# A change to a kernel

A Trainium2 kernel in raw Bass. Each change is traced through the code before it is run; then its result is given, and at the end why.

## The inputs

From the reference program:

~~~python
D_MODEL = 1024
BATCH = 1
SEQ = 512
DEPTH = 2
CHUNK = 64
N_MIXERS = 2
EPS = 1e-6
RET_HEADS = 4
RET_QK_DIM = D_MODEL // RET_HEADS
RET_V_DIM = 2 * D_MODEL // RET_HEADS
RET_QK_WIDTH = RET_HEADS * RET_QK_DIM
RET_WIDTH = RET_HEADS * RET_V_DIM
ROPE_BASE = 10000.0
ATT_HEADS = 16
ATT_HEAD_DIM = 2 * D_MODEL // ATT_HEADS
ATT_WIDTH = ATT_HEADS * ATT_HEAD_DIM
LEFT_CHUNKS = 8
BAND = (LEFT_CHUNKS + 1) * CHUNK
MAX_REL = 2 * CHUNK
N_RET_LAYERS = (DEPTH + 1) // 2
N_ATT_LAYERS = DEPTH // 2
DEPTH_2 = 1
D_MIX = 1024
GDN_HEADS = 4
GDN_HEAD_DIM = 128
GDN_WIDTH = 512
GDN_CONV = 4
GDN_CHUNK = 64
DSA_HEADS = 4
DSA_HEAD_DIM = 64
DSA_WIDTH = 256
DSA_Q_RANK = 256
DSA_KV_RANK = 128
IDX_HEADS = 4
IDX_DIM = 64
DSA_TOPK_MAX = 256
Q_BLOCK = 128
CONV_CH = 256
CONV_WIDTH = 31
MEM_LEN = 256
XA_HEADS = 4
XA_HEAD_DIM = 128
XA_WIDTH = 512
D_FF = 4 * D_MODEL
N_IN = 3 * GDN_WIDTH + GDN_WIDTH + 2 * GDN_HEADS + DSA_Q_RANK + DSA_KV_RANK + IDX_DIM + IDX_HEADS + 2 * CONV_CH
def setup_inputs(seed=0):
    out = dict(first_inputs(seed))
    for name, value in second_inputs(seed + 1).items():
        if name != "x":
            out[name + "_2"] = value
    return out
def setup_inputs(seed=0):
    import zlib
    import numpy as np
    out = dict(_drawn_inputs(seed))
    spreads = {}
    factors = {'att_q_g': 6.611,
     'att_k_g': 7.118,
     'norm_mix_2': 3.734,
     'gdn_norm_2': 8.0,
     'dsa_q_norm_2': 8.0,
     'dsa_k_norm_2': 8.0,
     'conv_dw_b_2': 6.028,
     'conv_ln_g_2': 28.724,
     'conv_ln_b_2': 22.474,
     'norm_mem_2': 8.0,
     'norm_cross_2': 8.0,
     'xa_q_norm_2': 8.0,
     'xa_k_norm_2': 8.0,
     'norm_mlp_2': 12.751}
    for name, (base, spread) in spreads.items():
        noise = np.random.default_rng([zlib.crc32(name.encode()), seed]).standard_normal(out[name].shape)
        drawn = base * np.exp(spread * noise) if base else spread * noise
        out[name] = __import__('jax').numpy.asarray(drawn.astype(out[name].dtype))
    for name, factor in factors.items():
        out[name] = (out[name] * factor).astype(out[name].dtype)
    return out
~~~

## The kernel

This version passes the check below. Parts that the changes do not touch are left out, as marked.

~~~python
from contextlib import ExitStack
import numpy as np
import concourse.bass as bass
from concourse import mybir
ALU = mybir.AluOpType
ACT = mybir.ActivationFunctionType
AX = mybir.AxisListType
F32 = mybir.dt.float32
F32R = mybir.dt.float32r
I32 = mybir.dt.int32
P = 128
D = 1024
S = 512
KT = D // P
NT = S // P
# ... lines 16 to 18 left out
RH, RQK, RV = 4, 256, 512
# ... lines 20 to 28 left out
RING = 4
# ... lines 30 to 64 left out
class Steps:
    def __init__(self, sem, known):
        self.sem, self.known, self.marks = sem, known, {}
        self.count, self.loop = BEFORE, None
    def done(self, name=None):
        self.count += 1
        if name is not None:
            self.marks[name] = (self.count, self.loop)
        return self.sem, 1
    def enter(self, loop, i, first=0):
        self.loop, self.start, self.i, self.first = loop, self.count, i, first
    def leave(self, turns):
        per = self.count - self.start
        self.marks["loop " + self.loop] = (per, self.start, self.first)
        self.count = self.start + turns * per
        self.loop = None
    def at(self, name, i=None):
        value, loop = self.known.get(name, (1, None))
        if loop is None:
            return self.sem, value
        per, start, first = self.known["loop " + loop]
        return self.sem, (i - first) * per + value
    def last(self):
        if self.loop is None:
            return self.sem, self.count
        per, start, first = self.known.get("loop " + self.loop, (0, 0, 0))
        return self.sem, (self.i - self.first) * per + self.count
    def after(self, name, turns):
        value, loop = self.known.get(name, (1, None))
        per, start, first = self.known.get("loop " + str(loop), (0, 0, 0))
        return self.sem, (turns - 1) * per + value
def build(nc, ins, out, known):
    ctx = ExitStack()
    with ctx:
        def sb(name, shape, dt=F32, where=ctx):
            return where.enter_context(nc.sbuf_tensor(name, shape, dt))
        def sem(name):
            return ctx.enter_context(nc.semaphore(name))
        small = sb("small", [P, NSMALL])
        const = sb("const", [P, NCONST])
        ones = sb("ones", [P, P])
        mod = sb("mod", [P, 2, 3, KT])
        gain = sb("gain", [P, 2, KT])
        cond = sb("cond", [P, 2, KT])
        sq = sb("sq", [P, 2, S])
        rs = sb("rs", [P, 3, 56])
        dg = sb("dg", [P, S])
# ... lines 112 to 126 left out
        ident = const[:, 0:P]
        def sm(name, a=0, n=None):
            c, w = SMALL[name]
            return small[:, c + a:c + a + (w if n is None else n)]
# ... lines 131 to 133 left out
        acc = [ctx.enter_context(nc.psum_tensor(f"acc{b}", [P, S], F32)) for b in range(2)]
        sc = [ctx.enter_context(nc.psum_tensor(f"sc{b}", [P, S], F32)) for b in range(2)]
        ob = [ctx.enter_context(nc.psum_tensor(f"ob{b}", [P, S], F32)) for b in range(2)]
        st = ctx.enter_context(nc.psum_tensor("st", [P, S], F32))
        bc = ctx.enter_context(nc.psum_tensor("bc", [P, S], F32))
        raw_full = [sem(f"raw_full{s}") for s in range(RING)]
        high_done = sem("high_done")
        split_done = sem("split_done")
        unit_used = sem("unit_used")
        slot_free = sem("slot_free")
        small_in, const_in, pos_in = sem("small_in"), sem("const_in"), sem("pos_in")
        x_in = [sem(f"x_in{t}") for t in range(NT)]
        decay_in, bias_in, mem_in = sem("decay_in"), [sem("bias_in0"), sem("bias_in1")], sem("mem_in")
        ada_in = [[sem(f"ada_in{n}{j}") for j in range(KT // 2)] for n in range(4)]
        gate_in = [sem(f"gate_in{k}") for k in range(KT)]
        small_w_in = sem("small_w_in")
        ada1_in = [sem("ada1_in0"), sem("ada1_in1")]
        out_done = sem("out_done")
        PE = Steps(sem("tensor_steps"), known.get("PE", {}))
        AC = Steps(sem("scalar_steps"), known.get("AC", {}))
# ... lines 154 to 159 stand in the diff
        def at(name, shape, offset, dt=F32):
            size = 4
            for n in shape[1:]:
                size *= n
            assert offset + size <= REGION, (name, offset + size)
            return nc.alloc_sbuf_tensor_at(name, shape, dt, offset=region + offset)
        KB = 1024
        Yh = at("Yh", [P, 16, S], 0, F32R)
# ... lines 168 to 174 stand in the diff
        ada_acc1 = at("ada_acc1", [P, 3 * D], W)
        ada_w1 = at("ada_w1", [P, 2, 3 * D], W + 12 * KB)
        q_ = at("ret_q", [P, 2, S], W)
        k_ = at("ret_k", [P, 2, S], W + 4 * KB)
# ... lines 179 to 258 left out
        kidx_in, levels_in, dsa_w_in = sem("kidx_in"), sem("levels_in"), sem("dsa_w_in")
# ... lines 260 to 287 left out
        U = {}
# ... lines 289 to 293 left out
        def rows(w, k0, k1, c0, n=P):
            return w[k0 * P:k1 * P, bass.ds(c0, n)].rearrange("(k p) n -> p k n", p=P)
        def product(e, bank, u, c, rhs_high, rhs_low, start=True, stop=True, k1=KT, inputs=None, late=None, hook=None):
# ... lines 297 to 311 left out
        def feat(e, bank, u, c, inputs=None):
            product(e, bank, u, c, lambda k: hh[:, k, :], lambda k: hl[:, k, :], inputs=inputs)
        def pair(e, u, c, inputs=None, free=None, high=None, low=None, hooks={}):
            high, low = (hh, hl) if high is None else (high, low)
            order = [(0, 0), (0, 1)]
            for k in range(KT):
                order += [(1, k)] + ([(0, k + 2)] if k + 2 < KT else [])
            for n, (b, k) in enumerate(order):
                s = (c + b) % RING
                if n in hooks:
                    hooks[n]()
                if k == 0:
                    e.wait_ge(split_done, u + b + 1)
                    if free is not None:
                        e.wait_ge(*free[b])
                if b == 0 and inputs is not None:
                    e.wait_ge(*V.at(f"{inputs}h{k}"))
                e.matmul(acc[b][:, :], wh[:, s, k, :], high[:, k, :], start=(k == 0), stop=False)
                e.matmul(acc[b][:, :], wh[:, s, k, :], low[:, k, :], start=False, stop=False)
                last = e.matmul(acc[b][:, :], wl[:, s, k, :], high[:, k, :], start=False, stop=(k == KT - 1))
                if k == KT - 1:
                    last.then_inc(unit_used, 1)
# ... lines 334 to 360 left out
        def step(e, ins, steps, name=None):
            ins.then_inc(*steps.done(name))
            e.wait_ge(*steps.last())
        def rsqrt(e, n, scale, name=None, c0=0):
# ... lines 365 to 402 left out
        def norm_vector(e, tag, g, bias=None, xin=None, normed=None, hhi=None, hlo=None, n=S):
            xin, normed, hhi, hlo = (xT, hn, hh, hl) if xin is None else (xin, normed, hhi, hlo)
# ... lines 405 to 429 left out
        def out_squares(e, tag, turns, tiles, before=None):
# ... lines 431 to 439 left out
        def add_squares(e, tag, b, i):
            e.wait_ge(*AC.at(f"{tag}sq{b}", i))
            e.wait_ge(*V.last())
            e.tensor_tensor(dg[:, :], dg[:, :], sq[:, b % 2, :], ALU.add).then_inc(*V.done(f"{tag}ss{b}"))
        def flat_high(e, tag, name, j, g):
            e.wait_ge(*V.at(f"{name}x{j}"))
            e.activation(hh[:, j, :], xT[:, j, :], ACT.Copy, scale=sm(g, j, 1)).then_inc(*AC.done(f"{tag}hi{j}"))
# ... lines 447 to 453 left out
        def out_tensor(e, tag, free, ready, gaps=None, between=None):
            c = U[tag]
            def turn(i):
                for half in range(2):
                    for b in range(2):
                        if half == 0:
                            e.wait_ge(*(free[b] if isinstance(i, int) and i == 0 else V.at(f"{tag}x{b}", i - 1)))
# ... lines 461 to 475 left out
        def out_vector(e, tag, gate, between=None, sums=True):
# ... lines 477 to 479 left out
            with e.Fori(0, KT // 2) as i:
# ... lines 481 to 494 left out
                V.leave(KT // 2)
        def gate_sum(e, k):
            if k == 0:
                step(e, e.tensor_scalar(ada_accg[:, :], ada_g0[:, 0, :], cond[:, 0, 0:1], None, ALU.mult), VG)
            else:
                step(e, e.scalar_tensor_tensor(out=ada_accg[:, :], in0=ada_g0[:, k, :], scalar=cond[:, 0, k:k + 1],
                                               in1=ada_accg[:, :], op0=ALU.mult, op1=ALU.add), VG, f"gate_sum{k}")
        def ada_columns(e, accum, n0, n1, name):
            for n in range(n0, n1):
                last = e.matmul(st[:, n:n + 1], accum[:, (n - n0) * P:(n - n0 + 1) * P], ones[:, 0:1], start=True, stop=True)
            last.then_inc(*PE.done(name))
        def count_from(e, steps):
            e.sem_inc(steps.sem, BEFORE)
        block = ctx.enter_context(nc.Block())
        @block.sync
        def _(e):
            def load(u, c, turn, src, k1=KT, n=P, col=0, k0=0):
                s = c % RING
                if c >= RING or not isinstance(turn, int):
                    e.wait_ge(split_done, u - RING + 1)
                e.dma_start(raw[:, s, k0:k1, col:col + n], src).then_inc(raw_full[s], 16)
            for t in range(NT):
                e.dma_start(x_tok[:, t, :], ins["x"][0, t * P:(t + 1) * P, :]).then_inc(x_in[t], 16)
            def load_ada0(n):
                part, k0 = ADA_PART[n]
                for j in range(KT // 2):
                    e.dma_start(ada_w0[n][:, 2 * j:2 * j + 2, :],
                                rows(ins["ada_w"][0], 2 * j, 2 * j + 2, part * D + k0 * P, S)).then_inc(ada_in[n][j], 16)
# ... lines 523 to 529 left out
            def load_ret(i, js):
                for j in js:
                    part, width, tile = columns_of[j]
                    c = U["ret"] + j
                    load(c + i * 12, c, i, rows(w, 0, KT, first[part] + i * width + tile * P))
            load_ret(0, range(2))
# ... lines 536 to 545 stand in the diff
                with e.Fori(0, KT // 2) as i:
                    for j in range(4):
                        c = U[name] + j
                        k0 = r0 + 8 * (j // 2)
                        load(c + i * 4, c, i, rows(w, k0, k0 + 8, (i * 2 + j % 2) * P))
            load_out("ret_out", ins["ret_w_out"][0])
            w1 = ins["att_w_in"][0]
            with e.Fori(0, AH // 2) as i:
# ... lines 554 to 565 left out
            def load_flat(name, w, k1, turns):
                with e.Fori(0, turns) as i:
# ... lines 568 to 580 left out
            for k0, k1 in PARTS:
                e.wait_ge(*AC.at(f"outc{k1 - 1}"))
                e.dma_start(out.rearrange("b (t p) d -> p (b t) d", p=P)[:, :, k0 * P:k1 * P],
                            x_tok[:, :, k0 * P:k1 * P]).then_inc(out_done, 16)
            e.wait_ge(out_done, 16 * len(PARTS))
        @block.gpsimd
        def _(e):
            def split(s, turn, k1=KT):
                u = turn * RING + s
                e.wait_ge(raw_full[s], turn * 16 + 16)
                if not isinstance(turn, int):
# ... lines 592 to 595 left out
                for k0 in range(0, k1, KT // 2):
                    low = e.tensor_tensor(wl[:, s, k0:k0 + KT // 2, :], raw[:, s, k0:k0 + KT // 2, :],
                                          wh[:, s, k0:k0 + KT // 2, :].bitcast(F32), ALU.subtract)
                low.then_inc(split_done, 1)
# ... lines 600 to 613 left out
            def split_low(u, half):
                s, k0 = u % RING, half * KT // 2
                e.wait_ge(high_done, u + 1)
                low = e.tensor_tensor(wl[:, s, k0:k0 + KT // 2, :], raw[:, s, k0:k0 + KT // 2, :],
                                      wh[:, s, k0:k0 + KT // 2, :].bitcast(F32), ALU.subtract)
                if half:
                    low.then_inc(split_done, 1)
            def add_taps(i):
                c = gcv[CONV_OF[i]][:, :]
                for k in range(1, GDN_TAPS):
                    e.wait_ge(*AC.at(f"g_tap{i}{k}"))
                    if k > 1:
                        e.wait_ge(*G.at(f"g_add{i}{k - 1}"))
                    e.tensor_tensor(c, c, gtap[k], ALU.add).then_inc(*G.done(f"g_add{i}{k}"))
# ... lines 628 to 636 left out
            for t in range(NT):
                e.wait_ge(*V.at(f"g_AT{t}"))
                step(e, e.tensor_tensor(gM0[t // 2][:, t % 2, :, :], gAT[:, t, :, :], every(glev[:, 0, :]), ALU.mult), G)
            def first_inverse(t):
                e.tensor_tensor(gTT[:, t, :, :], every(ident), gM0[t // 2][:, t % 2, :, :], ALU.subtract)\
                 .then_inc(*G.done(f"g_TT0{t}"))
            def decayed(t):
# ... lines 644 to 646 left out
                e.tensor_tensor(q, q, ged[t][:, :, :], ALU.mult).then_inc(*G.done(f"g_qe{t}"))
            e.wait_ge(unit_used, U["mix"] + len(MIX))
            first_inverse(0)
            for n in range(SLOTS):
# ... lines 651 to 653 left out
                e.tensor_tensor(gMT[:, n % 2, :, :], gAT[:, n % NT, :, :], every(glev[:, n // NT + 1, :]), ALU.mult)\
                 .then_inc(*G.done(f"g_M{n}"))
# ... lines 656 to 667 left out
        def _(e):
            count_from(e, AC)
            e.dma_start(small[:, :], ins["small"]).then_inc(small_in, 16)
            e.dma_start(const[:, :], ins["const"]).then_inc(const_in, 16)
            e.dma_start(pos[:, :], ins["positions"].to_broadcast([P, S])).then_inc(pos_in, 16)
            e.wait_ge(small_in, 16)
            e.activation(cond[:, 1, :], sm("c"), ACT.Tanh, scale=0.5).then_inc(*AC.done("cond_tanh"))
# ... lines 675 to 685 left out
                x_out(t, 0)
                x_out(t, 1)
            e.dma_start(dec[:, :], ins["decay"][0]).then_inc(decay_in, 16)
            e.dma_start(glev[:, :, :], ins["levels"].rearrange("p (l n) -> p l n", l=LEVELS)).then_inc(levels_in, 16)
# ... lines 690 to 696 stand in the diff
                e.wait_ge(*V.at(f"n0t{k}"))
                e.activation(hh[:, k, :], hn[:, k, :], ACT.Identity, bias=mod[:, 0, 0, k:k + 1]).then_inc(*AC.done(f"n0hi{k}"))
            with e.Fori(0, RH) as i:
                AC.enter("ret_scalar", i)
                c = U["ret"] + i * 12
# ... lines 702 to 714 left out
                def gate(n):
                    e.wait_ge(unit_used, c + 9 + n)
                    e.activation(s_[:, n, :], acc[n % 2][:, :], ACT.Tanh, scale=0.5).then_inc(*AC.done(f"r_th{n}"))
# ... lines 718 to 727 left out
                for n in range(4):
                    e.wait_ge(*V.at(f"r_y{n}", i))
                    e.activation(Yh[:, bass.ds(i * 4 + n, 1), :], o_[n].unsqueeze(1), ACT.Copy)\
# ... lines 731 to 734 left out
                AC.leave(RH)
            e.wait_ge(*V.after("r_yl3", RH))
            e.wait_ge(decay_in, 16 * (RH + 1))
# ... lines 738 to 763 left out
            def att_evict(i, t, j):
# ... lines 765 to 770 left out
                e.activation(dst, acc[j % 2][:, :], ACT.Copy,
                             scale=(qk_gain[:, 0:1] if j < 2 else 1.0)).then_inc(*AC.done(f"{t}qk{j}"))
# ... lines 773 to 795 left out
            def att_gate(i, t, h):
                e.wait_ge(unit_used, U["att"] + i * 8 + 7 + h)
                e.activation(ag[:, h, :], acc[h][:, :], ACT.Tanh, scale=0.5).then_inc(*AC.done(f"{t}th{h}"))
# ... lines 799 to 839 left out
            for n in range(KT):
# ... lines 841 to 844 left out
                e.activation(ph[:, n, :], xT[:, n, :], ACT.Copy, scale=sm("norm_mix", n, 1)).then_inc(*AC.done(f"nphi{n}"))
# ... lines 846 to 850 left out
            def mix_evict(p):
# ... lines 852 to 854 left out
                if name == "gate":
                    e.activation(cg[:, j, :], x[:, :], ACT.Tanh, scale=0.5).then_inc(*AC.done(f"mx{p}"))
# ... lines 857 to 868 left out
            def gdn_taps(i):
                name, h = TAPPED[i]
                j = FEATURE[name] + h
                for k in range(GDN_TAPS):
# ... lines 873 to 880 left out
                    elif i:
                        e.wait_ge(*G.at(f"g_add{i - 1}{k}"))
# ... lines 883 to 887 left out
            def gdn_tanh(i):
                e.wait_ge(*G.at(f"g_add{i}{GDN_TAPS - 1}"))
                if i >= 2:
                    e.wait_ge(*V.at(f"g_silu{i - 2}"))
                e.activation(gth[i % 2][:, :], gcv[CONV_OF[i]][:, :], ACT.Tanh, scale=0.5).then_inc(*AC.done(f"g_th{i}"))
# ... lines 893 to 914 left out
            for p in range(len(MIX)):
# ... lines 916 to 946 left out
                if p == 9:
# ... lines 948 to 950 left out
                    e.activation(gc[:, 0, 0:GH], sm("gdn_a_log"), ACT.Exp).then_inc(*AC.done("g_ea"))
                    e.wait_ge(*V.at("g_abs"))
                    e.activation(gc[:, 2, :], gc[:, 2, :], ACT.Exp, scale=-1.0).then_inc(*AC.done("g_ex"))
# ... lines 954 to 973 left out
                if p == 22:
                    for j in range(2):
                        e.wait_ge(*V.at(f"c_t{j}"))
                        step(e, e.activation(co[:, j, :], co[:, j, :], ACT.Identity, bias=sm("conv_ln_b", j, 1)), AC)
                        e.activation(csq[:, j, :], co[:, j, :], ACT.Tanh, scale=0.5).then_inc(*AC.done(f"c_sth{j}"))
# ... lines 979 to 993 left out
            for j in range(2):
                e.wait_ge(*V.at(f"c_y{j}"))
                e.activation(Mh[:, 6 + j, :], co[:, j, :], ACT.Copy, scale=0.5).then_inc(*AC.done(f"c_hi{j}"))
            def gdn_values(t):
                e.wait_ge(*PE.at(f"g_vtok{t}"))
                for h in range(GH):
                    r = 4 * t + h
                    e.activation(gvtok[:, t, h, :], (st, bc)[t % 2][:, h * P:(h + 1) * P], ACT.Copy,
                                 scale=gc[:, 11, r:r + 1]).then_inc(*AC.done(f"g_vb{t}"))
# ... lines 1003 to 1009 left out
            def dsa_probs(g, h, part):
                if g:
                    e.wait_ge(*PE.at("d_o0"))
                e.wait_ge(*PE.at(f"d_pt{g}{h}{part}"))
                a = 0
                for n in range(*TURNED[part]):
                    w_ = (NT - n) * P
                    e.activation(dP[:, h, KOFF[n]:KOFF[n] + w_], bc[:, a:a + w_], ACT.Copy)\
                     .then_inc(*AC.done(f"d_ptc{g}{h}{part}"))
# ... lines 1019 to 1022 left out
            for n in range(SLOTS + 2):
# ... lines 1024 to 1036 left out
                if 6 <= n < 10:
# ... lines 1038 to 1040 left out
                    e.activation(gzth[:, j % 2, :], gz[:, j, :], ACT.Tanh, scale=0.5).then_inc(*AC.done(f"g_zth{j}"))
# ... lines 1042 to 1051 left out
            for t in range(NT):
                if t:
# ... lines 1054 to 1056 left out
                    e.activation(gwT[:, t, :, :], heads(ob[t % 2]), ACT.Copy, scale=-1.0).then_inc(*AC.done(f"g_wc{t}"))
            for t in range(NT):
                e.wait_ge(*PE.at(f"g_vn{t}"))
                e.activation(gvn[:, t % 2, :, :], heads(sc[t % 2]), ACT.Copy).then_inc(*AC.done(f"g_vnc{t}"))
# ... lines 1061 to 1101 left out
            def cross_query(h):
# ... lines 1103 to 1105 left out
                e.activation(xq[:, h, :], acc[h % 2][:, :], ACT.Copy, scale=qk_gain[:, 2:3]).then_inc(*AC.done(f"x_q{h}"))
# ... lines 1107 to 1131 left out
            for half in range(2):
# ... lines 1133 to 1136 left out
                with e.Fori(0, 4) as i:
                    AC.enter(f"mlp{half}_scalar", i)
                    for j in range(4):
# ... lines 1140 to 1144 left out
                        e.activation(Yh[:, bass.ds(i * 4 + j, 1), :], sq[:, b, :].unsqueeze(1), ACT.Copy)\
                         .then_inc(*AC.done(f"f{half}yh{j}"))
                    AC.leave(4)
            for k in range(KT):
                e.wait_ge(*PE.at(f"out{k}"))
                e.activation(x_tok[:, :, k * P:(k + 1) * P], acc[k % 2][:, :].rearrange("p (t n) -> p t n", t=NT),
                             ACT.Copy).then_inc(*AC.done(f"outc{k}"))
# ... lines 1152 to 1157 stand in the diff
                for half in range(2):
                    if t >= 1:
                        e.wait_ge(*AC.at(f"x{2 * t + half - 2}"))
                    for k in range(4):
# ... lines 1162 to 1185 stand in the diff
                tok(e, c + 4, U["ret"] + 4, "r_v0", [AC.at("r_qk0", i), AC.at("r_qk1", i)])
                tok(e, c + 6, U["ret"] + 6, "r_v1", [AC.at("r_v00", i), AC.at("r_v01", i)])
                e.wait_ge(*V.at("r_rope3", i))
                for n in range(NT):
                    if n >= 2:
                        e.wait_ge(*V.at(f"r_s{n - 2}", i))
                    for d in range(2):
                        last = e.matmul(sc[n % 2][:, 0:(NT - n) * P], k_[:, d, n * P:(n + 1) * P],
                                        q_[:, d, n * P:S], start=(d == 0), stop=(d == 1))
                    last.then_inc(*PE.done(f"r_sc{n}"))
                for n in range(2):
                    e.wait_ge(*AC.at(f"r_v1{n}", i))
                    feat(e, acc[n], c + 8 + n, U["ret"] + 8 + n)
# ... lines 1199 to 1210 left out
                feat(e, acc[0], c + 10, U["ret"] + 10)
                e.wait_ge(*AC.at("r_sq3", i))
                columns(e, sq[:, 1, :], 0, False, "last", "r_cols3")
                e.wait_ge(*V.at("r_g1", i))
# ... lines 1215 to 1221 stand in the diff
            free = [V.after("r_g2", RH), V.after("r_g3", RH)]
            def ada1_columns(k):
                n0 = 3 * k
                for n in range(n0, min(n0 + 3, 16)):
                    last = e.matmul(st[:, n:n + 1], ada_acc1[:, n * P:(n + 1) * P], ones[:, 0:1], start=True, stop=True)
# ... lines 1227 to 1244 left out
            columns(e, dg, 0, "first", False)
            e.wait_ge(*AC.at(f"ret_outsq{KT - 1}"))
            columns(e, sq[:, 1, :], 0, False, "last", f"n1cols{KT - 1}")
            for n in range(16, 24):
                last = e.matmul(sc[0][:, n:n + 1], ada_acc1[:, n * P:(n + 1) * P], ones[:, 0:1], start=True, stop=True)
            last.then_inc(*PE.done("ada1gate"))
            norm_spread(e, "n1")
            def att_scores(i, t, h, n):
# ... lines 1253 to 1259 left out
                e.matmul(sc[n % 2][:, 0:(n + 1) * P], aq[:, h, n * P:(n + 1) * P], ak[:, h, 0:(n + 1) * P],
                         start=True, stop=True).then_inc(*PE.done(f"{t}sc{h}{n}"))
            def att_turned(i, t, h, n):
# ... lines 1263 to 1269 left out
                for m in range(n, NT):
                    last = e.transpose(ob[n % 2][:, (m - n) * P:(m - n + 1) * P],
                                       aS[:, h, QOFF[m] + n * P:QOFF[m] + (n + 1) * P], ident)
# ... lines 1273 to 1313 left out
            def att_vg(i, t):
# ... lines 1315 to 1325 left out
                e.wait_ge(*V.at(f"{t}k0", i))
# ... lines 1327 to 1441 left out
            def gdn_totals():
# ... lines 1443 to 1445 left out
                e.matmul(bc[:, 16:32], ones[:, :], gc[:, 5, :], start=True, stop=True).then_inc(*PE.done("g_dl"))
# ... lines 1447 to 1543 left out
            def dsa_scores(g, h, part):
                r0 = h * DD
                i = g * 2 + h
                if part:
                    e.wait_ge(*V.at(f"d_s{i}{part - 1}"))
# ... lines 1549 to 1555 left out
                last.then_inc(*PE.done(f"d_sc{i}{part}"))
            def dsa_transposes(g, h, part):
                e.wait_ge(*V.at(f"d_norm{g}{h}"))
                if part or h:
                    e.wait_ge(*AC.at(f"d_ptc{g}{h}{part - 1}" if part else f"d_ptc{g}02"))
# ... lines 1561 to 1567 left out
                last.then_inc(*PE.done(f"d_pt{g}{h}{part}"))
# ... lines 1569 to 1575 left out
            def inverse_back(n):
                e.wait_ge(*(V.at(f"g_TT{n - 4}") if n >= 4 else G.at(f"g_TT0{n}")))
# ... lines 1578 to 1581 left out
            def inverse_left(n):
                e.wait_ge(*G.at(f"g_M{n}"))
# ... lines 1584 to 1650 left out
            def scan_out(t):
                e.wait_ge(*AC.at(f"g_vnc{t}"))
                if t == 0:
                    e.wait_ge(*G.at("g_qe3"))
# ... lines 1655 to 1748 left out
            pair(e, U["xa_q"], U["xa_q"], "nx", [V.at(f"mix_outx{KT - 2 + b}") for b in range(2)],
                 hooks={4: last_key_sums})
# ... lines 1751 to 1811 left out
            for half in range(2):
                c = U[f"mlp_in{half}"]
                with e.Fori(0, 4) as i:
                    PE.enter(f"mlp_in{half}", i)
                    pair(e, c + i * 4, c, "nf" if half == 0 else None, [AC.at(f"f{half}r{j + 2}", i - 1) for j in range(2)])
# ... lines 1817 to 1819 left out
                    PE.leave(4)
                if half == 0:
                    e.wait_ge(*V.at("nfss"))
                    columns(e, dg, 0, "first", "last", "nfcols")
# ... lines 1824 to 1829 left out
        def _(e):
            count_from(e, V)
            count_from(e, VG)
            e.memset(ones[:, :], 1.0).then_inc(*V.done("ones"))
            e.wait_ge(small_in, 16)
            e.wait_ge(*AC.at("cond_tanh"))
            step(e, e.scalar_tensor_tensor(out=cond[:, 1, :], in0=cond[:, 1, :], scalar=1.0, in1=sm("c"),
                                           op0=ALU.add, op1=ALU.mult), V)
            step(e, e.tensor_scalar(cond[:, 0, :], cond[:, 1, :], 0.5, None, ALU.mult), V, "cond")
            step(e, e.tensor_tensor(qk_gain[:, 0:1], sm("att_q_g"), sm("att_k_g"), ALU.mult), V)
            def modulation(layer, n0, n1, name):
                cols = mod[:, layer, :, :].rearrange("p a k -> p (a k)")
                step(e, e.tensor_tensor(cols[:, n0:n1], st[:, n0:n1], sm(f"ada_b{layer}", n0, n1 - n0), ALU.add),
                     V, name)
            def gains(layer):
                step(e, e.scalar_tensor_tensor(out=gain[:, layer, :], in0=mod[:, layer, 1, :], scalar=1.0,
                                               in1=sm(f"norm_g{layer}"), op0=ALU.add, op1=ALU.mult), V)
            e.wait_ge(pos_in, 16)
            step(e, e.tensor_copy(ang[:, :], pos[:, :]), V)
            step(e, e.tensor_scalar(ang[:, :], ang[:, :], sm("inv_freq"), None, ALU.mult), V)
            step(e, e.tensor_scalar(tmp[:, 0, :], ang[:, :], 1.0 / TURN, ROUND, ALU.mult, ALU.add), V)
            step(e, e.tensor_scalar(tmp[:, 0, :], tmp[:, 0, :], -ROUND, None, ALU.add), V)
            for part in TURN_PARTS:
                step(e, e.scalar_tensor_tensor(out=ang[:, :], in0=tmp[:, 0, :], scalar=-part, in1=ang[:, :],
                                               op0=ALU.mult, op1=ALU.add), V)
            step(e, e.tensor_scalar(ang[:, :], ang[:, :], PI_BELOW, -PI_BELOW, ALU.min, ALU.max), V)
            step(e, e.scalar_tensor_tensor(out=tmp[:, 1, :], in0=ang[:, :], scalar=-1.0, in1=ang[:, :],
                                           op0=ALU.mult, op1=ALU.max), V)
            step(e, e.tensor_scalar(tmp[:, 1, :], tmp[:, 1, :], -1.0, TURN / 4, ALU.mult, ALU.add), V, "angles")
# ... lines 1859 to 1873 stand in the diff
            def normed(k):
                e.scalar_tensor_tensor(out=hn[:, k, :], in0=xT[:, k, :], scalar=gain[:, 0, k:k + 1], in1=bc[:, :],
                                       op0=ALU.mult, op1=ALU.mult).then_inc(*V.done(f"n0t{k}"))
            def low(k):
                e.wait_ge(*AC.at(f"n0hi{k}"))
# ... lines 1879 to 1898 stand in the diff
            e.wait_ge(*AC.at("rope"))
            with e.Fori(0, RH) as i:
                V.enter("ret_vector", i)
                c = U["ret"] + i * 12
# ... lines 1903 to 1913 left out
                for n in range(NT):
                    e.wait_ge(*PE.at(f"r_sc{n}", i))
                    e.tensor_tensor(t_[:, KOFF[n]:KOFF[n] + (NT - n) * P], sc[n % 2][:, 0:(NT - n) * P],
                                    dec[:, 0:(NT - n) * P], ALU.mult).then_inc(*V.done(f"r_s{n}"))
                def gate(n):
                    e.wait_ge(*AC.at(f"r_th{n}", i))
                    e.scalar_tensor_tensor(out=s_[:, n, :], in0=s_[:, n, :], scalar=1.0, in1=acc[n % 2][:, :],
                                           op0=ALU.add, op1=ALU.mult).then_inc(*V.done(f"r_g{n}"))
# ... lines 1922 to 1928 left out
                def rest(n):
                    e.wait_ge(*AC.at(f"r_yh{n}", i))
                    e.tensor_tensor(Yl[:, bass.ds(i * 4 + n, 1), :], o_[n].unsqueeze(1),
# ... lines 1932 to 1942 left out
                V.leave(RH)
            e.wait_ge(*PE.at("ada0gate"))
            modulation(0, 16, 24, "mod0gate")
            def ada1_sum(k):
                e.wait_ge(ada1_in[k % 2], k // 2 * 16 + 16)
                if k == 0:
                    step(e, e.tensor_scalar(ada_acc1[:, :], ada_w1[:, 0, :], cond[:, 0, 0:1], None, ALU.mult), V, "ada1sum0")
# ... lines 1950 to 1956 left out
            def ret_out_sum(n):
                e.wait_ge(*AC.at(f"ret_outsq{n}"))
                if n == 0:
                    e.tensor_copy(dg[:, :], sq[:, 0, :]).then_inc(*V.done("ret_outss0"))
                else:
                    e.wait_ge(*V.at(f"ret_outss{n - 1}"))
                    e.tensor_tensor(dg[:, :], dg[:, :], sq[:, n % 2, :], ALU.add).then_inc(*V.done(f"ret_outss{n}"))
# ... lines 1964 to 1990 left out
            def att_scores(i, t, h, n):
                x = aS[:, h, QOFF[n]:QOFF[n] + (n + 1) * P]
                r = h * 4 + n
                e.wait_ge(*PE.at(f"{t}sc{h}{n}", i))
# ... lines 1995 to 1997 left out
                e.tensor_reduce(amax[:, 2, r:r + 1], x, AX.X, ALU.max).then_inc(*V.done())
# ... lines 1999 to 2068 left out
            def att_out_sum(n):
                e.wait_ge(*AC.at(f"att_outsq{n}"))
                if n == 0:
                    e.tensor_copy(dg[:, :], sq[:, 0, :]).then_inc(*V.done("att_outss0"))
                else:
                    e.wait_ge(*V.at(f"att_outss{n - 1}"))
                    e.tensor_tensor(dg[:, :], dg[:, :], sq[:, n % 2, :], ALU.add).then_inc(*V.done(f"att_outss{n}"))
# ... lines 2076 to 2120 left out
            def conv_tap(j, k):
                w_ = small[:, cw + j * CONVW + CONVW - 1 - k:cw + j * CONVW + CONVW - k]
                if k == 0:
                    e.wait_ge(*V.at(f"c_in{j}"))
                    e.tensor_scalar(co[:, j, :], sc[j][:, :], w_, None, ALU.mult).then_inc(*V.done(f"c_{k}{j}"))
# ... lines 2126 to 2271 left out
            e.tensor_scalar(rs[:, 1, 0:32], st[:, 0:32], 0.25, EPS, ALU.mult, ALU.add).then_inc(*V.done())
            e.tensor_scalar(rs[:, 1, 32:36], st[:, 32:36], 1.0 / (2 * P), EPS, ALU.mult, ALU.add).then_inc(*V.done())
# ... lines 2274 to 2299 left out
            def dsa_scores(g, h, part):
                i = g * 2 + h
                e.wait_ge(*PE.at(f"d_sc{i}{part}"))
                if g:
                    e.wait_ge(*PE.at(f"d_pt0{h}{(1, 2, 2)[part]}"))
                a = 0
                for n in range(*SCORES[part]):
# ... lines 2307 to 2310 left out
                    e.scalar_tensor_tensor(out=x, in0=st[:, a:a + w_], scalar=dsc[:, col:col + 1], in1=m,
                                           op0=ALU.mult, op1=ALU.add).then_inc(*V.done(f"d_s{i}{part}"))
# ... lines 2313 to 2386 left out
            def scaled(t):
                e.wait_ge(*PE.at(f"g_obc{t}"))
                e.scalar_tensor_tensor(out=goz[:, t, :, :], in0=goz[:, t, :, :], scalar=gc[:, 14, 0:1],
                                       in1=bank((bc, sc[0])[t % 2]), op0=ALU.mult, op1=ALU.mult).then_inc(*V.done(f"g_y{t}"))
            def low(t):
                e.wait_ge(*AC.at(f"g_hi{t}"))
                e.tensor_tensor(Ml[:, 0:GH, t * P:(t + 1) * P], goz[:, t, :, :],
                                Mh[:, 0:GH, t * P:(t + 1) * P].bitcast(F32), ALU.subtract).then_inc(*V.done(f"g_lo{t}"))
# ... lines 2395 to 2419 left out
            def mix_out_sum(j):
                e.wait_ge(*AC.at(f"mix_outsq{j}"))
                if j == 0:
                    e.tensor_copy(dg[:, :], sq[:, 0, :]).then_inc(*V.done("mix_outss0"))
                else:
                    e.wait_ge(*V.at(f"mix_outss{j - 1}"))
                    e.tensor_tensor(dg[:, :], dg[:, :], sq[:, j % 2, :], ALU.add).then_inc(*V.done(f"mix_outss{j}"))
# ... lines 2427 to 2505 left out
            step(e, e.tensor_tensor(dg[:, :], fsq[:, 0, :], fsq[:, 1, :], ALU.add), V)
            for j in range(2, KT):
                e.wait_ge(*AC.at(f"nfsq{j}"))
                step(e, e.tensor_tensor(dg[:, :], dg[:, :], fsq[:, j, :], ALU.add), V, "nfss" if j == KT - 1 else None)
            def mlp_out(half):
                c = U[f"mlp_out{half}"]
                with e.Fori(0, KT // 2) as i:
                    V.enter(f"mlp_out{half}", i)
                    for b in range(2):
# ... lines 2515 to 2517 left out
                        e.tensor_tensor(x, ob[b][:, :].unsqueeze(1), x, ALU.add).then_inc(*V.done(f"mlp_out{half}x{b}"))
                    V.leave(KT // 2)
            for half in range(2):
                with e.Fori(0, 4) as i:
                    V.enter(f"mlp{half}_vector", i)
                    for j in range(4):
# ... lines 2524 to 2528 left out
                        e.tensor_tensor(Yl[:, y, :], x.unsqueeze(1), Yh[:, y, :].bitcast(F32), ALU.subtract)\
                         .then_inc(*V.done(f"f{half}yl{j}"))
                    V.leave(4)
                if half == 0:
                    e.wait_ge(*PE.at("nfcols"))
                    step(e, e.tensor_scalar(rs[:, 1, 0:NT], st[:, 0:NT], 1.0 / D, EPS, ALU.mult, ALU.add), V)
                    roots(e, 0, NT, None)
# ... lines 2536 to 2542 stand in the diff
    i, j = np.arange(P)[:, None], np.arange(P)[None, :]
    def put(name, table):
        c, w = CONST[name]
        const[:, c:c + w] = table
    put("ident", i == j)
# ... lines 2548 to 2553 left out
    gamma = 1.0 - 2.0 ** (-5.0 - np.arange(RH))
# ... lines 2555 to 2558 left out
def lay_out(x):
# ... lines 2560 to 2569 left out
    small = {
        "c": cols(a["c"]), "norm_g0": cols(a["norm_g"][0]), "norm_g1": cols(a["norm_g"][1]),
        "ada_b0": cols(a["ada_b"][0]), "ada_b1": cols(a["ada_b"][1]), "ret_gn_g": cols(a["ret_gn_g"]),
# ... lines 2573 to 2593 left out
def program(nc, given):
    ins = {name: nc.dram_tensor(f"in_{name}", list(v.shape), mybir.dt.from_np(v.dtype), kind="ExternalInput").ap()
# ... lines 2596 to 2598 left out
def kernel(**inputs):
# ... lines 2600 to 2603 left out
    known = {}
    for _ in range(2):
        nc = bacc.Bacc("TRN2", target_bir_lowering=False, num_devices=1, dynamic_dma_scratch_size=1024)
        ins, out = program(nc, given)
        known = build(nc, ins, out, known)
    r = run_bass_kernel_spmd(nc, [{f"in_{name}": v for name, v in given.items()}], core_ids=[0])
    return r.results[0]["out"]
~~~

## The check

Each version is built for the chip and then run in the instruction-level simulator with its race detector on. The run must end, and the outputs must be finite and agree with the reference within bounds. A version can fail by a data race, a semaphore race, a deadlock, NaN or inf, wrong values, a read of memory that it has not written, or a refusal by the build. The simulator fills memory that was never written with NaN and refuses most reads of bytes that still belong to an earlier tile.

## Change 1, to the kernel above

~~~diff
--- before.py
+++ after.py
@@ -154,6 +154,7 @@
         V = Steps(sem("vector_steps"), known.get("V", {}))
         G = Steps(sem("gpsimd_steps"), known.get("G", {}))
         VG = Steps(sem("gate_sums"), known.get("VG", {}))
+        PA = Steps(sem("ada_columns"), known.get("PA", {}))
         base = sb("region", [P, REGION // 4])
         region = nc.sbuf_base - REGION
         assert region % ROW == 0
@@ -168,7 +169,7 @@
         Yl = at("Yl", [P, 16, S], 32 * KB, F32R)
         W = 64 * KB
         ada_w0 = [at(f"ada_w0{n}", [P, KT, S], n * 16 * KB) for n in range(4)]
-        ADA_PART = [(1, 0), (1, 4), (0, 0), (0, 4)]
+        ADA_PART = [(1, 0), (0, 0), (1, 4), (0, 4)]
         ada_g0 = at("ada_g0", [P, KT, D], 0)
         x_tok = at("x_tok", [P, NT, D], W)
         ada_accg = at("ada_accg", [P, D], W + 39 * KB)
@@ -536,10 +537,12 @@
             load_ada0(2)
             load_ada0(3)
             load_ret(0, range(2, 4))
-            e.wait_ge(*PE.at("ada1"))
+            e.wait_ge(*PA.at("scale0"))
+            e.wait_ge(*V.at("shift_sum1"))
+            load_ret(0, range(4, 6))
             for k in range(KT):
                 e.dma_start(ada_g0[:, k, :], ins["ada_w"][0, k * P:(k + 1) * P, 2 * D:3 * D]).then_inc(gate_in[k], 16)
-            load_ret(0, range(4, 12))
+            load_ret(0, range(6, 12))
             with e.Fori(1, RH) as i:
                 load_ret(i, range(12))
             def load_out(name, w, r0=0):
@@ -690,7 +693,7 @@
             e.wait_ge(*V.at("angles"))
             e.activation(sin_[:, :], ang[:, :], ACT.Sin).then_inc(*AC.done())
             e.activation(cos_[:, :], tmp[:, 1, :], ACT.Sin).then_inc(*AC.done("rope"))
-            e.wait_ge(*V.at("mod02"))
+            e.wait_ge(*V.at("mod01"))
             for k in range(KT):
                 if k == 4:
                     e.wait_ge(*V.at("mod03"))
@@ -1152,6 +1155,7 @@
         @block.tensor
         def _(e):
             count_from(e, PE)
+            count_from(e, PA)
             e.wait_ge(const_in, 16)
             for t in range(NT):
                 e.wait_ge(x_in[t], 16)
@@ -1162,24 +1166,33 @@
                         last = e.transpose(ob[half][:, k * P:(k + 1) * P],
                                            x_tok[:, t, (4 * half + k) * P:(4 * half + k + 1) * P], ident)
                     last.then_inc(*PE.done(f"x{2 * t + half}"))
-            def ada_part(n):
-                if n >= 2:
-                    e.wait_ge(*V.at(f"mod0{n - 2}"))
+            def scale_columns(n):
+                part, k0 = ADA_PART[n]
+                c = part * KT + k0
                 for k in range(KT):
                     if k % 2 == 0:
                         e.wait_ge(ada_in[n][k // 2], 16)
-                    last = e.matmul(sc[n % 2][:, :], cond[:, 0, k:k + 1].to_broadcast([P, P]), ada_w0[n][:, k, :],
-                                    start=(k == 0), stop=(k == KT - 1))
-                last.then_inc(*PE.done(f"ada{n}"))
+                    for j in range(4):
+                        last = e.matmul(st[:, c + j:c + j + 1], ada_w0[n][:, k, j * P:(j + 1) * P], cond[:, 0, k:k + 1],
+                                        start=(k == 0 and j == 0), stop=(k == KT - 1 and j == 3))
+                last.then_inc(*PA.done(f"scale{n}"))
+            def shift_columns(n):
+                part, k0 = ADA_PART[n]
+                c = part * KT + k0
+                e.wait_ge(*V.at(f"shift_sum{n}"))
+                for j in range(4):
+                    last = e.matmul(st[:, c + j:c + j + 1], ada_accg[:, (k0 + j) * P:(k0 + j + 1) * P], ones[:, 0:1],
+                                    start=True, stop=True)
+                last.then_inc(*PA.done(f"shift{n}"))
             e.wait_ge(*V.at("cond"))
-            ada_part(0)
+            scale_columns(0)
             norm_spread(e, "n0")
-            for n in range(1, 4):
-                ada_part(n)
-            with e.Fori(0, RH) as i:
-                PE.enter("ret_tensor", i)
+            shift_columns(1)
+            scale_columns(2)
+            def ret_head(i):
                 c = U["ret"] + i * 12
-                pair(e, c, U["ret"], "n0", [V.at(f"r_g{j + 2}", i - 1) for j in range(2)])
+                pair(e, c, U["ret"], "n0", [V.at(f"r_g{j + 2}", i - 1) for j in range(2)],
+                     hooks={7: lambda: shift_columns(3)} if isinstance(i, int) else {})
                 for j in range(2, 4):
                     e.wait_ge(*AC.at(f"r_oc{j}", i - 1))
                     feat(e, ob[j % 2], c + j, U["ret"] + j)
@@ -1215,7 +1228,11 @@
                 feat(e, acc[1], c + 11, U["ret"] + 11)
                 e.wait_ge(*V.at("r_root", i))
                 spread(e, "r_bc")
-                PE.leave(RH)
+            ret_head(0)
+            with e.Fori(1, RH) as i:
+                PE.enter("ret_tensor", i, 1)
+                ret_head(i)
+                PE.leave(RH - 1)
             e.wait_ge(*VG.at(f"gate_sum{KT - 1}"))
             ada_columns(e, ada_accg, 16, 24, "ada0gate")
             ready = [V.after("r_yl3", RH // 2), V.after("r_yl3", RH)]
@@ -1859,15 +1876,24 @@
             e.wait_ge(*AC.at(f"n0ss{NT - 1}"))
             step(e, e.tensor_scalar(rs[:, 1, 0:NT], tc[:, :, 0], 1.0 / D, EPS, ALU.mult, ALU.add), V)
             roots(e, 0, NT, "n0root")
-            def ada_part(n):
+            def shift_sum(n):
+                half = n // 2
+                for k in range(KT):
+                    if k % 2 == 0:
+                        e.wait_ge(ada_in[n][k // 2], 16)
+                    x = ada_w0[n][:, k, :]
+                    if k == 0:
+                        step(e, e.tensor_scalar(sc[half][:, :], x, cond[:, 0, 0:1], None, ALU.mult), V)
+                    else:
+                        o = sc[half][:, :] if k < KT - 1 else ada_accg[:, half * S:(half + 1) * S]
+                        step(e, e.scalar_tensor_tensor(out=o, in0=x, scalar=cond[:, 0, k:k + 1], in1=sc[half][:, :],
+                                                       op0=ALU.mult, op1=ALU.add), V, f"shift_sum{n}")
+            def ada_mod(n):
                 part, k0 = ADA_PART[n]
-                e.wait_ge(*PE.at(f"ada{n}"))
-                picked = dg[:, :].rearrange("p (k n) -> p k n", k=4)
-                step(e, e.tensor_tensor(picked, sc[n % 2][:, :].rearrange("p (k n) -> p k n", k=4),
-                                        ident.unsqueeze(1).to_broadcast([P, 4, P]), ALU.mult), V)
+                c = part * KT + k0
+                e.wait_ge(*PA.at(f"{'scale' if part else 'shift'}{n}"))
                 m = mod[:, 0, part, k0:k0 + 4]
-                step(e, e.tensor_reduce(m, picked, AX.X, ALU.add), V)
-                step(e, e.tensor_tensor(m, m, sm("ada_b0", part * KT + k0, 4), ALU.add), V, f"mod0{n}")
+                step(e, e.tensor_tensor(m, st[:, c:c + 4], sm("ada_b0", c, 4), ALU.add), V, f"mod0{n}")
                 if part == 1:
                     step(e, e.scalar_tensor_tensor(out=gain[:, 0, k0:k0 + 4], in0=m, scalar=1.0,
                                                    in1=sm("norm_g0", k0, 4), op0=ALU.add, op1=ALU.mult), V)
@@ -1879,20 +1905,27 @@
                 e.scalar_tensor_tensor(out=hl[:, k, :], in0=hn[:, k, :], scalar=mod[:, 0, 0, k:k + 1],
                                        in1=hh[:, k, :].bitcast(F32), op0=ALU.add, op1=ALU.subtract)\
                  .then_inc(*V.done(f"n0h{k}"))
-            ada_part(0)
+            shift_sum(1)
+            ada_mod(0)
             e.wait_ge(*AC.at(f"x{2 * NT - 1}"))
             e.wait_ge(*PE.at("n0bc"))
-            for k in range(4):
+            normed(0)
+            ada_mod(1)
+            for k in range(1, 4):
                 normed(k)
-            ada_part(1)
-            for k in range(4, KT):
-                normed(k)
-            ada_part(2)
             for k in range(4):
                 low(k)
-            ada_part(3)
-            for k in range(4, KT):
-                low(k)
+            shift_sum(3)
+            ada_mod(2)
+            normed(4)
+            ada_mod(3)
+            normed(5)
+            low(4)
+            normed(6)
+            low(5)
+            normed(7)
+            low(6)
+            low(7)
             for k in range(KT):
                 e.wait_ge(gate_in[k], 16)
                 gate_sum(e, k)
@@ -2536,7 +2569,7 @@
                     step(e, e.tensor_tensor(rs[:, 0, 0:NT], rs[:, 0, 0:NT], rs[:, 0, 0:NT], ALU.mult), V, "nfroot")
                     e.wait_ge(*AC.at("nfscale"))
                 mlp_out(half)
-    return {"PE": (PE.marks), "AC": AC.marks, "V": V.marks, "G": G.marks, "VG": VG.marks}
+    return {"PE": (PE.marks), "AC": AC.marks, "V": V.marks, "G": G.marks, "VG": VG.marks, "PA": PA.marks}
 def constants():
     import numpy as np
     const = np.zeros((P, NCONST), np.float32)
~~~

### Trace

1. The hunks in order.
   - New `PA` Steps object with semaphore `ada_columns`.
   - `ADA_PART` becomes scale-low, shift-low, scale-high, shift-high.
   - Sync waits `PA.scale0` and `V.shift_sum1`, then issues units 4 and 5, the gate loads, and units 6 to 11.
   - Scalar waits `mod01` instead of `mod02`.
   - Tensor counts `PA` from `BEFORE`. `scale_columns` and `shift_columns` write single columns of bank `st`, replacing broadcast products in `sc`. Head 0 is peeled, with a hook at 7 in its `pair`, and the loop runs 1 to 3.
   - Vector gains `shift_sum` (writes `sc[half]`, then half of `ada_accg`) and an `ada_mod` that reads `st`; `normed` and `low` are reordered.
   - `PA` joins the returned marks.

2. Do the peeled counts still match? Head 0 records marks with loop None, then the loop overwrites them with first = 1. `PE.at(name, i)` is `(i - 1) * per + value`, so i = 0 gives `value - per`, head 0's own count provided both bodies make equally many PE increments. The hook increments `PA`, so they do. At i = 3 it gives value + 2·per, and `PE.leave(RH - 1)` adds 3·per. `after` ignores `first`, but the printed ret uses are `V.after`, whose loop is unchanged. A PE use in the hidden lines cannot be judged.

3. Are the region bytes safe? `ada_g0` covers 0 to 32 KiB, over `ada_w0[0]` and `ada_w0[1]`. The first is read by `scale_columns(0)`, the second by `shift_sum(1)`. The two sync waits name exactly those readers. `ada_w0[2]` and `ada_w0[3]` lie under `Yl`, which Vector writes only after `ada_mod(2)` waits for scale2 and `shift_sum(3)` has been stepped.

4. `ada_accg` is now written earlier, at W + 39 KiB for 4 KiB. `gate_sum(0)` overwrites it after `ada_mod(3)` has waited for shift3, and PE completes in order, so shift1 is also past. Whether another early buffer shares those bytes lies in left-out lines.

5. Operands and values. `shift_sum` has one PSUM input and one SBUF input, with fp32 output, which is legal on Vector. The product with weights as stationary and `cond[:, 0, k:k+1]` moving gives one feature per partition, matching `mod`. Columns are 8–11 (scale0), 0–3 (shift1), 12–15 (scale2) and 4–7 (shift3).

6. Accumulation in `st`. For scale0, start is set only at k = 0, j = 0, clearing the whole bank's bits. Columns 9, 10 and 11 then find clear bits and overwrite, and k = 1..7 add. No other group is issued inside the 32 matmuls. The shift columns are complete with one matmul each, so a later clear does not lose their data. Values hold.

7. Does head 0's hook close a cycle? Order entries are n = 0 (0,0), 1 (0,1), 2 (1,0), 3 (0,2), 4 (1,1), 5 (0,3), 6 (1,2), 7 (0,4). The hook precedes the first use of `n0h4`; `n0h0` to `n0h3` precede `shift_sum(3)` on Vector. But `free[1]` at n = 2 is `V.at("r_g3", -1)`, the pre-loop total less the increments that follow r_g3 in a turn. `ada_mod(3)` holds back eight V increments: mod03, three of `normed`, four of `low`. The four `r_y` and four `r_yl` marks alone make eight, if they all follow r_g3. Their order is partly in left-out lines, so no deadlock is shown.

8. Sync order. Units 4 and 5 wait for `split_done` 1 and 2, which need only units 0 and 1. Unit 8 needs a used unit, hence the hook, hence `ada_in[3]`, issued earlier. The chain moves forward.

9. Who separates accesses to bank `st`? PE waits `V.at("shift_sum1")`, then writes columns 0–3. Vector's next work after `shift_sum(1)` is `ada_mod(0)`, which waits for scale0 and reads `st[:, 8:12]`. After shift_sum1 nothing orders that read against the shift1 matmuls: one is a Vector read and the other a TensorE write of the same bank on all four quadrants.

10. Does disjointness of columns help? The Trainium skill, in its PSUM page, says two engines on one bank and quadrant at once collide even at disjoint columns, with no arbitration, and that guarding must be by bank and quadrant. So differing columns do not close it.

11. Next pair: after shift1 PE goes directly into `scale_columns(2)`. Its only waits are on `ada_in[2]`; none is on Vector. Vector's `ada_mod(1)` is released by shift1 and reads `st[:, 0:4]`. The 32 matmuls to columns 12–15 can run under that read. The old `ada_part` had the wait `V.at(f"mod0{n - 2}")` before reusing a bank, and alternated `sc[0]` and `sc[1]`; both are gone.

12. Third pair: the hook waits only for shift_sum3, then writes columns 4–7. Vector, having finished shift_sum3, goes into `ada_mod(2)` and reads columns 12–15. Again no printed wait orders them.

13. Remaining Scalar reads: tiles 0 to 3 need shift-low, which is mod01, and tiles 4 to 7 still wait mod03. `normed(4)` follows `ada_mod(2)`, which writes its gain. These are ordered.

14. Weighing. The arithmetic, slot reuse and semaphore counts hold in the printed lines. The certain defect is lack of ordering between PE writes and Vector reads of bank `st`, first at shift1 against `ada_mod(0)`, with two more pairs behind it. The data bytes are disjoint, so a detector that works by bytes would let it through with right values. By the bank rule it should be reported as a conflict. The forecast is a data race in PSUM.

Verdict before the run: it fails with a data race (chance of passing: 33 in 100).

### Result

The version failed with a data race.

~~~text
PsumBankConflict: PSUM bank conflict (core 0): DVE READ(st) and the earlier PE WRITE(st) both use PSUM bank 6, partitions 0-31, and nothing orders them: the earlier instruction is PE instruction #72 and engine DVE is only synchronized with PE instructions through #64.
Prior Instruction I-3068 :  PE Matmult out=[dt.float32@st_set+3:[[512, 128], [1, 1]]] in=[dt.float32@ones_set:[[128, 128], [1, 1]], dt.float32@ada_accg_63_set+384:[[1024, 128], [1, 128]]] start_tensor_calc=True stop_tensor_calc=True tile_size=(128, 128) tile_position=(0, 0)  update:S[ada_columns]++1
Current Instruction I-9314 : DVE TensorTensor wait:S[ada_columns]>=129 out=[dt.float32@mod_set+8:[[48, 128], [1, 4]]] in=[dt.float32@st_set+8:[[512, 128], [1, 4]], dt.float32@small_set+32:[[252, 128], [1, 4]]] op=AluOpType.add  update:S[vector_steps]++1
~~~

## Trying a fix

Step 9 found it: PE #72 is the last shift1 matmul, `st` column 3; DVE's `ada_mod(0)` reads columns 8–11 after scale0 alone (129, PE through #64). Steps 11 and 12 name two further pairs. Each PE group must wait for the preceding `mod0` read.

~~~diff
--- before.py
+++ after.py
@@ -1168,4 +1168,6 @@
                     last.then_inc(*PE.done(f"x{2 * t + half}"))
             def scale_columns(n):
+                if n:
+                    e.wait_ge(*V.at(f"mod0{n - 1}"))
                 part, k0 = ADA_PART[n]
                 c = part * KT + k0
@@ -1180,5 +1182,5 @@
                 part, k0 = ADA_PART[n]
                 c = part * KT + k0
-                e.wait_ge(*V.at(f"shift_sum{n}"))
+                e.wait_ge(*V.at(f"mod0{n - 1}"))
                 for j in range(4):
                     last = e.matmul(st[:, c + j:c + j + 1], ada_accg[:, (k0 + j) * P:(k0 + j + 1) * P], ones[:, 0:1],
~~~

Vector marks `mod00`, `mod01` and `mod02` on the instructions that read `st`, so shift1, scale2 and shift3 now follow those reads. `mod00` and `mod02` come after `shift_sum1` and `shift_sum3` on Vector, so the replaced wait is still covered. Each mark needs only an earlier PE group, so no cycle is added and no count changes. The risk left is a hidden fault: other users of `ada_accg`'s bytes, or head 0's `free` counts. Chance of passing: 76 in 100.

The patched version passed the check.

The run confirms the repair in the simulator; the patched version was not run on a chip. The patch cures the fault, giving up the overlap of `scale_columns(2)` with Vector's work up to `mod01`. No run tested its three waits separately. "Each mark needs only an earlier PE group" is false: `mod01` also follows `AC.at(f"x{2 * NT - 1}")`, and `mod02` follows the `n0hi` waits in `low`. Nor "must" each group wait: scale0 has no earlier read.

## Why change 1 failed

Two engines may not use one PSUM bank and quadrant at the same time, even at disjoint columns; the message and the PSUM page of the Trainium skill both go by bank and quadrant. In the passing kernel the products alternated between `sc[0]` and `sc[1]`, and `V.at(f"mod0{n - 2}")` held back each reuse until Vector had read the bank. On a chip the fault would do harm: the page says colliding accesses are not arbitrated, raise an error and mostly give the reader wrong data.

The trace in hindsight. Steps 9 and 10 decided it. Step 12 claims too much with "no printed wait orders them", and so does step 14 in counting "two more pairs" in the certain defect. Ahead of the hook, head 0's `pair` also waits `V.at("r_g3", -1)`, the pre-loop total less the V increments that follow r_g3 in a turn. Ten V increments follow mod02 before the loop, so if at most ten follow r_g3, that wait puts the `ada_mod(2)` read before the shift3 matmuls. The left-out lines decide this; in the patched version the wait for mod02 orders the pair either way.

The hedge in step 14 about a detector that works by bytes is settled: for two engines in PSUM this one goes by bank and quadrant. The failing run stopped at the first pair, so it reported nothing on those of steps 11 and 12. Steps 2, 4 and 7 rested partly on left-out lines. The patched version keeps the peel, the `ada_accg` use and the hook at 7, so those doubts close for the simulator.

To carry over. When matmul results move to columns of one shared PSUM bank, check that every access by one engine is ordered, one way or the other, against every access by another engine to the same bank and quadrant; disjoint columns do not separate them.
